# A change to a kernel

A Trainium2 kernel in Tile for eight cores. Each change is traced through the code before it is run; then its result is given, and at the end why.

## The inputs

From the reference program:

~~~python
D_MODEL = 2048
BATCH = 1
SEQ = 1024
DEPTH = 1
MIX_WIDTH = D_MODEL
LRU_WIDTH = MIX_WIDTH // 2
LRU_BLOCKS = 8
LRU_BLOCK_DIM = LRU_WIDTH // LRU_BLOCKS
CONV_WIDTH = 4
LRU_C = 8.0
ATT_WIDTH = MIX_WIDTH - LRU_WIDTH
ATT_HEADS = 8
HEAD_DIM = ATT_WIDTH // ATT_HEADS
KV_LATENT = 256
IDX_HEADS = 16
IDX_DIM = 64
INDEX_TOPK = 256
Q_BLOCK = 128
REL_BUCKETS = 32
REL_MAX_DIST = 128
EPS = 1e-6
IN_SIZES = (
    LRU_WIDTH,
    LRU_WIDTH,
    ATT_HEADS * HEAD_DIM,
    KV_LATENT,
    ATT_WIDTH,
    IDX_HEADS * IDX_DIM,
    IDX_DIM,
    IDX_HEADS,
)
IN_COLS = sum(IN_SIZES)
IN_SPLITS = tuple(int(v) for v in np.cumsum(IN_SIZES)[:-1])
kernel_name = "hymba_rglru_dsa_hybrid"
_drawn_inputs = setup_float32
def setup_float32(seed: int = 0) -> dict:
    key = jax.random.key(0)
    ks = jax.random.split(key, 20)
    f32 = jnp.float32
    nrm = lambda k, shape, scale: jax.random.normal(k, shape, f32) * scale
    a0 = jax.random.uniform(ks[9], (DEPTH, LRU_WIDTH), f32, 0.9, 0.999)
    s0 = a0 ** (1.0 / LRU_C)
    lam = jnp.log(s0) - jnp.log1p(-s0)
    return {
        "x": nrm(ks[0], (BATCH, SEQ, D_MODEL), 1.0),
        "norm_g": 1.0 + nrm(ks[1], (DEPTH, D_MODEL), 0.02),
        "w_in": nrm(ks[2], (DEPTH, D_MODEL, IN_COLS), D_MODEL ** -0.5),
        "conv_w": nrm(ks[3], (DEPTH, CONV_WIDTH, LRU_WIDTH), CONV_WIDTH ** -0.5),
        "conv_b": nrm(ks[4], (DEPTH, LRU_WIDTH), 0.01),
        "lru_wa": nrm(ks[5], (DEPTH, LRU_BLOCKS, LRU_BLOCK_DIM, LRU_BLOCK_DIM), LRU_BLOCK_DIM ** -0.5),
        "lru_ba": nrm(ks[6], (DEPTH, LRU_WIDTH), 0.01),
        "lru_wx": nrm(ks[7], (DEPTH, LRU_BLOCKS, LRU_BLOCK_DIM, LRU_BLOCK_DIM), LRU_BLOCK_DIM ** -0.5),
        "lru_bx": nrm(ks[8], (DEPTH, LRU_WIDTH), 0.01),
        "lru_lambda": lam,
        "ckv_norm_g": 1.0 + nrm(ks[10], (DEPTH, KV_LATENT), 0.02),
        "idx_k_norm_g": 1.0 + nrm(ks[11], (DEPTH, IDX_DIM), 0.02),
        "idx_k_norm_b": nrm(ks[12], (DEPTH, IDX_DIM), 0.01),
        "w_uk": nrm(ks[13], (DEPTH, ATT_HEADS, HEAD_DIM, KV_LATENT), HEAD_DIM ** -0.5),
        "w_uv": nrm(ks[14], (DEPTH, ATT_HEADS, KV_LATENT, HEAD_DIM), KV_LATENT ** -0.5),
        "w_out": nrm(ks[15], (DEPTH, MIX_WIDTH, D_MODEL), MIX_WIDTH ** -0.5),
        "rel_bias": nrm(ks[16], (REL_BUCKETS, ATT_HEADS), 0.5),
        "final_norm_g": 1.0 + nrm(ks[17], (D_MODEL,), 0.02),
    }
def setup_float32(seed=0):
    import zlib
    import numpy as np
    out = dict(_drawn_inputs(seed))
    spreads = {}
    factors = {'norm_g': 4.841,
     'conv_b': 10.77,
     'lru_ba': 64.0,
     'lru_bx': 64.0,
     'ckv_norm_g': 8.0,
     'idx_k_norm_g': 8.0,
     'idx_k_norm_b': 8.0,
     'final_norm_g': 8.002}
    for name, (base, spread) in spreads.items():
        noise = np.random.default_rng([zlib.crc32(name.encode()), seed]).standard_normal(out[name].shape)
        drawn = base * np.exp(spread * noise) if base else spread * noise
        out[name] = __import__('jax').numpy.asarray(drawn.astype(out[name].dtype))
    for name, factor in factors.items():
        out[name] = (out[name] * factor).astype(out[name].dtype)
    return out
def setup_inputs():
    return {k: jnp.asarray(v).astype(jnp.bfloat16) for k, v in setup_float32(0).items()}
~~~

## The kernel

This version passes the check below. Lines that stand in the diff are not repeated here, as marked.

~~~python
import math
from contextlib import ExitStack
import ml_dtypes
import numpy as np
import concourse.bass as bass
from concourse import mybir
F32 = mybir.dt.float32
BF = mybir.dt.bfloat16
H16 = mybir.dt.float16
A = mybir.AluOpType
ACT = mybir.ActivationFunctionType
NEG = -1.0e30
EPS = 1e-6
# ... lines 14 to 19 stand in the diff
        "conv_w": (None, None, SHARD),
        "conv_b": (None, SHARD),
        "lru_wa": (None, SHARD, None, None),
        "lru_ba": (None, SHARD),
        "lru_wx": (None, SHARD, None, None),
        "lru_bx": (None, SHARD),
        "lru_lambda": (None, SHARD),
    }
def _t5_bucket(dist):
    n = np.maximum(dist, 0)
    nf = np.maximum(n, 1).astype(np.float32)
    large = 16 + (np.log(nf / np.float32(16)) / np.float32(math.log(8.0)) * np.float32(16)).astype(np.int32)
    return np.where(n < 16, n, np.minimum(large, 31))
def _tables():
    bf = ml_dtypes.bfloat16
    i = np.arange(128)
    tbl = np.zeros((15, 128, 128), np.float32)
    for dlt in range(15):
        dd = dlt - 7
        tbl[dlt] = np.where(8 * i[None, :] + dd <= 8 * i[:, None], 0.0, NEG)
    m = np.arange(256)
    oh = np.zeros((32, 15, 256), np.float32)
    for dlt in range(15):
        b = _t5_bucket(8 * (127 - m) - (dlt - 7))
        oh[b, dlt, m] = 1.0
    st = np.zeros((8, 128, 8), np.float32)
    for j in range(8):
        n = (8 * i + j + 1).astype(np.float64)
        st[j, :, 0] = 1.0 / n
        st[j, :, 1] = -np.sqrt(np.maximum(TOPK - 1, 0) / np.maximum(n - TOPK + 1, 1)) - 1e-3
        st[j, :, 2] = np.sqrt(np.maximum(n - TOPK, 0) / TOPK) + 1e-3
        st[j, :, 3] = np.where(n <= TOPK, -1.0e29, 0.0)
    return tbl.astype(bf), oh.reshape(32, 15 * 256).astype(bf), st
def kernel(tc, ins, outs, dbg=None):
    nc = tc.nc
    pid = nc.partition_id()
    G = [list(range(8))]
    x, w_in = ins["x"][0], ins["w_in"][0]
    out = outs[0][0]
    tbl_np, oh_np, st_np = _tables()
    tbl_d = nc.inline_tensor(tbl_np, name="c_tbl")
    oh_d = nc.inline_tensor(oh_np, name="c_oh")
    st_d = nc.inline_tensor(st_np, name="c_st")
    id_d = nc.inline_tensor(np.eye(128, dtype=np.float32), name="c_id")
    fl_d = nc.inline_tensor(np.eye(128)[::-1].astype(ml_dtypes.bfloat16), name="c_fl")
    v_d = nc.dram_tensor("v_bias", [8, 8, 256], BF)
    def dump(name, ap):
        if dbg is not None and name in dbg:
            nc.sync.dma_start(out=dbg[name][:, :], in_=ap)
    with ExitStack() as es:
        P = es.enter_context(tc.tile_pool(name="sb", bufs=1))
        PS = es.enter_context(tc.psum_pool(name="ps", bufs=1))
        def t(shape, dt, name, tag=None, bufs=1):
            return P.tile(shape, dt, name=name, tag=tag or name, bufs=bufs)
        def big(name):
            return PS.tile([128, 1024], F32, name=name, tag="big", bufs=3)
# ... lines 76 to 197 stand in the diff
        k_all = k_allf[:, :, 0:128].bitcast(BF)
        qi_src = t([128, 8, 2, 128], BF, "qi_src", tag="qix", bufs=2)
        qi_all = t([128, 8, 2, 128], BF, "qi_all", tag="qix", bufs=2)
        c_src = t([128, 512], H16, "c_src")
        c_all = t([128, 8, 512], H16, "c_all")
        q_src = t([128, 8, 128], H16, "q_src", tag="s2", bufs=4)
        q_all = t([128, 8, 128], H16, "q_all")
        gb_src = t([128, 8, 128], H16, "gb_src", tag="s2", bufs=4)
# ... lines 206 to 275 stand in the diff
            for half in range(2):
                rs = slice(4 * half, 4 * half + 4)
                cs = slice(512 * half, 512 * half + 512)
                for n, (a, b) in enumerate(((0, 0), (1, 0), (0, 1))):
                    for ps, pr in ((pa, slice(0, 64)), (pb, slice(64, 128))):
                        TE.matmul(ps[:, cs], lhsT=qi_all[pr, s, a, :], rhs=k_all[pr, rs, 128 * b:128 * b + 128],
# ... lines 282 to 291 stand in the diff
        for k in range(K16):
# ... lines 293 to 299 stand in the diff
        V.tensor_tensor(xa[:, 3:1027].rearrange("p (i r) -> p r i", r=8), p_xa, rr_il, A.mult)
        xc = LR("xc")
        V.tensor_scalar(xc[:], xa[:, 0:1024], lru_s[:, 0:1], lru_s[:, 4:5], A.mult, A.add)
        for jj in range(1, 4):
            V.scalar_tensor_tensor(xc[:], xa[:, jj:jj + 1024], lru_s[:, jj:jj + 1], xc[:], A.mult, A.add)
        xch = t([128, 1024], H16, "xch", tag="s2", bufs=4)
        AC.copy(xch[:], xc[:])
        p_ga = proj(2, "p_ga")
        ga = LR("ga")
        V.tensor_tensor(ga[:].rearrange("p (i r) -> p r i", r=8), p_ga, rr_il, A.mult)
        p_gb = proj(3, "p_gb")
        gb = LR("gb")
        V.tensor_tensor(gb[:].rearrange("p (r i) -> p r i", r=8), p_gb, rr_il, A.mult)
        thb = LR("thb")
        AC.activation(thb[:], gb[:], ACT.Tanh, scale=0.5)
        V.scalar_tensor_tensor(thb[:], thb[:], 1.0, gb[:], A.add, A.mult)
        AC.activation(gb_src[:].rearrange("p r i -> p (r i)"), thb[:], ACT.Copy, scale=0.5)
        inc = cc.remote_dma_broadcast_einops(gb_all[:], gb_src[:], remote_sem=cc.sems[4], rearrange="R p S f -> S p R f")
        cc.wait_inc(cc.sems[4], inc, acquire=[gb_all[:]])
        th = []
        for n in range(2):
            pg_ = big(f"p_gate{n}")
            for h in range(2):
                TE.matmul(pg_[:, 512 * h:512 * h + 512], lhsT=wax[:, n, :], rhs=xch[:, 512 * h:512 * h + 512], start=True, stop=True)
            tt = LR(f"th{n}")
            AC.activation(tt[:], pg_[:], ACT.Tanh, bias=hba[:, n:n + 1], scale=0.5)
            th.append(tt)
        av = LR("av")
        AC.activation(av[:], th[0][:], ACT.Exp, bias=nsp4[:], scale=nsp4[:])
        AC.activation(th[0][:], th[0][:], ACT.Tanh, bias=sp4[:], scale=sp4[:])
        om = LR("om")
        V.tensor_tensor(om[:], av[:], av[:], A.mult)
        V.scalar_tensor_tensor(om[:], om[:], 1.0, th[0][:], A.add, A.mult)
        V.scalar_tensor_tensor(th[1][:], th[1][:], 1.0, xc[:], A.add, A.mult)
        AC.activation(om[:], om[:], ACT.Sqrt, scale=0.25)
        V.memset(om[:, 0:1], 0.5)
        V.tensor_tensor(th[1][:], th[1][:], om[:], A.mult)
        hs = LR("hs")
        V.tensor_tensor_scan(hs[:], av[:], th[1][:], 0.0, A.mult, A.add)
        tha = LR("tha")
        AC.activation(tha[:], ga[:], ACT.Tanh, scale=0.5)
        V.scalar_tensor_tensor(tha[:], tha[:], 1.0, ga[:], A.add, A.mult)
        V.scalar_tensor_tensor(ya_src[:].rearrange("p s i -> p i s"), tha[:].rearrange("p (i s) -> p i s", s=8), 0.5,
                               hs[:].rearrange("p (i s) -> p i s", s=8), A.mult, A.mult)
        inc = cc.remote_dma_broadcast_einops(ya_all[:], ya_src[:], remote_sem=cc.sems[5], rearrange="R p S f -> S p R f")
        cc.wait_inc(cc.sems[5], inc, acquire=[ya_all[:]])
        qabs = t([128, 8, 2, 128], H16, "qabs")
        L = t([128, 8, 1024], F32, "L", tag="bigA")
        for h in range(8):
            pq = small(f"pq{h}", (128, 2, 128))
            for ct in range(2):
                TE.matmul(pq[:, ct, :], lhsT=w_uk[:, h, ct * 128:ct * 128 + 128], rhs=q_all[:, h, :], start=True, stop=True)
            AC.activation(qabs[:, h, :, :], pq[:], ACT.Copy, scale=128 ** -0.5)
            bh = t([128, 8, 128], BF, f"bh{h}", tag="s2", bufs=4)
            src = bass.AP(v_d, h * 2048, [[1, 128], [256, 8], [1, 128]])
            nc.sync.dma_start(out=bh[:], in_=src)
            pl = big(f"pl{h}")
            for half in range(2):
                for ct in range(2):
                    TE.matmul(pl[:, 512 * half:512 * half + 512], lhsT=qabs[:, h, ct, :],
# ... lines 360 to 436 stand in the diff
                    TE.matmul(po[:, ct, :], lhsT=c_all[:, r, ct * 128:ct * 128 + 128], rhs=pT[:, r, :], start=(r == 0), stop=(r == 7))
            oT = t([128, 2, 128], H16, f"oT{h}", tag="oT", bufs=2)
            V.tensor_copy(oT[:], po[:])
            py = small(f"py{h}", (128, 128))
            for ct in range(2):
# ... lines 442 to 455 stand in the diff
        fr = t([128, 1], F32, "fr")
        V.tensor_reduce(fr[:], fs[:], mybir.AxisListType.X, A.add)
        V.tensor_scalar(fr[:], fr[:], 1.0 / D, EPS, A.mult, A.add)
        PO.tensor_tensor(fr[:], fr[:], nhalf[:], A.pow)
        o_src = t([128, 4, 512], BF, "o_src", tag="o4")
        for c4 in range(4):
            V.scalar_tensor_tensor(o_src[:, c4, :], xres2[c4 // 2][:, 512 * (c4 % 2):512 * (c4 % 2) + 512], fr[:], gfin[:, 512 * c4:512 * c4 + 512], A.mult, A.mult)
        o_big = t([128, 4, 8, 512], BF, "o_big", tag="bigA")
        o_all = [o_big[:, c4] for c4 in range(4)]
        cc_cm.__exit__(None, None, None)
        ov = out.rearrange("(i r) c -> i r c", r=8)
        with tc.collective(replica_groups=G, shared_outs=[o_big[:]], sems=4) as c2_:
            for c4 in range(4):
                inc = c2_.remote_dma_broadcast_einops(o_all[c4], o_src[:, c4, :], remote_sem=c2_.sems[c4], repeat="R p f -> S p R f")
                c2_.wait_inc(c2_.sems[c4], inc, acquire=[o_all[c4]])
                (nc.sync, nc.scalar)[c4 % 2].dma_start(out=ov[:, :, 512 * c4:512 * c4 + 512], in_=o_all[c4])
~~~

## The check

Each version is built for the chip and then run in the instruction-level simulator with its race detector on. The run must end, and the outputs must be finite and agree with the reference within bounds. A version can fail by a data race, a semaphore race, a deadlock, NaN or inf, wrong values, a read of memory that it has not written, or a refusal by the build. The simulator fills memory that was never written with NaN and refuses most reads of bytes that still belong to an earlier tile. Tile gives a tile its slot at its first write; tiles of one tag take their slots in the order in which the code first writes them, while other ready work may be reordered; a deadlock over slots is found when the kernel is built. The race detector takes semaphore waits and drains, with what follows from them, as order. Queue order serves between TensorE's matmuls and transposes, except in the row-tile case below; on another engine it does not order a compute instruction's write after an earlier compute instruction's read, whatever the distance. It also counts as data races, when nothing orders them, two engines on one PSUM bank and 32-partition quadrant, reads included; two matmuls from different row tiles of one tiling mode into one bank and quadrant; and two Pool instructions in which different Q7 cores both read or both write the same 16 partitions, the cores being counted from each operand's start partition. A wait on an engine's compute instruction covers its earlier compute instructions. Most reads of SBUF or PSUM bytes last written under another tensor's name are refused, padding included.

## Change 1, to the kernel above

~~~diff
--- before.py
+++ after.py
@@ -14,6 +14,7 @@
 S, D, K16 = 1024, 2048, 16
 TOPK = 256
 ROUNDS = 8
+NS4 = 6
 SHARD = ("core_a", "core_b", "hbm")
 def input_shard_spec():
     return {
@@ -76,122 +77,23 @@
         def small(name, shape=(128, 512), dt=F32):
             return PS.tile(list(shape), dt, name=name, tag="small", bufs=2)
         V, AC, PO, TE = nc.vector, nc.scalar, nc.gpsimd, nc.tensor
+        xT = t([128, K16, S], BF, "xT", tag="bigA")
+        wv = w_in.rearrange("(k p) c -> p k c", p=128)
+        x_own = t([128, D], BF, "x_own")
+        idf = t([128, 128], F32, "idf")
+        flip = t([128, 128], BF, "flip")
         g16 = t([16, 128], BF, "g16")
-        PO.dma_start(out=g16[:], in_=ins["norm_g"][0].rearrange("(k p) -> k p", p=128))
-        idf = t([128, 128], F32, "idf")
-        PO.dma_start(out=idf[:], in_=id_d[:, :])
-        flip = t([128, 128], BF, "flip")
-        PO.dma_start(out=flip[:], in_=fl_d[:, :])
         rows8 = t([8, 128], BF, "rows8")
-        PO.dma_start(out=rows8[0:4, :], in_=ins["conv_w"][0])
-        PO.dma_start(out=rows8[4:5, :], in_=ins["conv_b"][:, :])
-        PO.dma_start(out=rows8[5:6, :], in_=ins["lru_ba"][:, :])
-        PO.dma_start(out=rows8[6:7, :], in_=ins["lru_bx"][:, :])
-        PO.dma_start(out=rows8[7:8, :], in_=ins["lru_lambda"][:, :])
-        xT = t([128, K16, S], BF, "xT", tag="bigA")
-        for k in range(K16):
-            nc.sync.dma_start_transpose(out=xT[:, k, :], in_=x[:, k * 128:(k + 1) * 128])
-        wv = w_in.rearrange("(k p) c -> p k c", p=128)
-        wA = []
-        for c in range(4):
-            w = t([128, 4, 464], BF, f"wA{c}", tag="s4w", bufs=16)
-            ks = slice(4 * c, 4 * c + 4)
-            AC.dma_start(out=w[:, :, 0:128], in_=wv[:, ks, bass.ds(pid * 128 + 4352, 128)])
-            AC.dma_start(out=w[:, :, 128:208], in_=wv[:, ks, 5376:5456])
-            AC.dma_start(out=w[:, :, 208:464], in_=wv[:, ks, 3072:3328])
-            wA.append(w)
-        x_own = t([128, D], BF, "x_own")
-        AC.dma_start(out=x_own[:], in_=x.rearrange("(i j) d -> i j d", j=8)[:, bass.ds(pid, 1), :].rearrange("i j d -> i (j d)"))
-        wB = []
-        for c in range(4):
-            w = t([128, 4, 512], BF, f"wB{c}", tag="s4w", bufs=16)
-            ks = slice(4 * c, 4 * c + 4)
-            for n, off in enumerate((2048, 0, 1024, 3328)):
-                AC.dma_start(out=w[:, :, 128 * n:128 * n + 128], in_=wv[:, ks, bass.ds(pid * 128 + off, 128)])
-            wB.append(w)
         cb = t([128, 8, 128], BF, "cb")
-        PO.dma_start(out=cb[:], in_=tbl_d[bass.ds(7 - pid, 8), :, :].rearrange("r q i -> q r i"))
         st = t([128, 8], F32, "st")
-        PO.dma_start(out=st[:], in_=st_d[bass.ds(pid, 1), :, :].rearrange("j q c -> q (j c)"))
-        oh = [t([32, 1920], BF, f"oh{n}", tag="s4", bufs=6) for n in range(2)]
-        for n in range(2):
-            PO.dma_start(out=oh[n][:], in_=oh_d[:, 1920 * n:1920 * n + 1920])
+        oh = [t([32, 1920], BF, f"oh{n}", tag="s4", bufs=NS4) for n in range(2)]
         relb = t([32, 8], BF, "relb")
-        PO.dma_start(out=relb[:], in_=ins["rel_bias"][:, :])
         gck = t([128, 256], BF, "gck")
-        PO.dma_start(out=gck[:], in_=ins["ckv_norm_g"][:, :].partition_broadcast(128) if False else ins["ckv_norm_g"][0].partition_broadcast(128))
-        gik = t([128, 64], BF, "gik")
-        PO.dma_start(out=gik[:], in_=ins["idx_k_norm_g"][0].partition_broadcast(128))
-        bik = t([128, 64], BF, "bik")
-        PO.dma_start(out=bik[:], in_=ins["idx_k_norm_b"][0].partition_broadcast(128))
+        gik = t([128, 2, 64], BF, "gik")
+        bik = t([128, 2, 64], BF, "bik")
         wax = t([128, 2, 128], BF, "wax")
-        PO.dma_start(out=wax[:, 0, :], in_=ins["lru_wa"][0, 0])
-        PO.dma_start(out=wax[:, 1, :], in_=ins["lru_wx"][0, 0])
         w_uk = t([128, 8, 256], BF, "w_uk")
-        PO.dma_start(out=w_uk[:], in_=ins["w_uk"][0].rearrange("h d c -> d h c"))
         w_uv = t([128, 8, 2, 128], BF, "w_uv")
-        PO.dma_start(out=w_uv[:], in_=ins["w_uv"][0].rearrange("h (t c) d -> c h t d", c=128))
-        idh = t([128, 128], H16, "idh")
-        V.tensor_copy(idh[:], idf[:])
-        idb = t([128, 128], BF, "idb")
-        V.tensor_copy(idb[:], idf[:])
-        ones = t([128, 128], F32, "ones")
-        V.memset(ones[:], 1.0)
-        nhalf = t([128, 1], F32, "nhalf")
-        V.memset(nhalf[:], -0.5)
-        phalf = t([128, 1], F32, "phalf")
-        V.memset(phalf[:], 0.5)
-        pg = small("pg", (128, 16), BF)
-        TE.transpose(pg[:], g16[:], idb[0:16, 0:16])
-        gT = t([128, 16], F32, "gT")
-        V.tensor_copy(gT[:], pg[:])
-        pr8 = small("pr8", (128, 8), BF)
-        TE.transpose(pr8[:], rows8[:], idb[0:8, 0:8])
-        lru_s = t([128, 8], F32, "lru_s")
-        V.tensor_copy(lru_s[:], pr8[:])
-        hba = t([128, 2], F32, "hba")
-        V.tensor_scalar(hba[:], lru_s[:, 5:7], 0.5, None, A.mult)
-        sp4 = t([128, 1], F32, "sp4")
-        AC.activation(sp4[:], lru_s[:, 7:8], ACT.Softplus, scale=-1.0)
-        V.tensor_scalar(sp4[:], sp4[:], 4.0, None, A.mult)
-        nsp4 = t([128, 1], F32, "nsp4")
-        V.tensor_scalar(nsp4[:], sp4[:], -1.0, None, A.mult)
-        vb = [t([8, 1920], BF, f"vb{n}", tag="s4", bufs=6) for n in range(2)]
-        for n in range(8):
-            pv = small(f"pv{n}", (8, 480))
-            TE.matmul(pv[:], lhsT=relb[:], rhs=oh[n // 4][:, 480 * (n % 4):480 * (n % 4) + 480], start=True, stop=True)
-            AC.copy(vb[n // 4][:, 480 * (n % 4):480 * (n % 4) + 480], pv[:])
-        v_all = nc.dram_tensor("v_all", [8, 15 * 256], BF)
-        for n in range(2):
-            nc.sync.dma_start(out=v_all[:, 1920 * n:1920 * n + 1920], in_=vb[n][:])
-        nc.sync.dma_start(out=v_d[:, :, :].rearrange("h a m -> h (a m)"), in_=v_all[:, bass.ds((7 - pid) * 256, 2048)])
-        W16 = [t([128, 4, 464], H16, f"W16_{c}", tag="s4w", bufs=16) for c in range(4)]
-        Wlo = t([128, K16, 208], BF, "Wlo", tag="Wlo")
-        W2 = [t([128, 4, 512], H16, f"W2_{c}", tag="s4w", bufs=16) for c in range(4)]
-        p_qi = big("p_qi")
-        p_sh = small("p_sh")
-        for k in range(K16):
-            w = wA[k // 4]
-            V.tensor_scalar(W16[k // 4][:, k % 4, :], w[:, k % 4, :], gT[:, k:k + 1], None, A.mult)
-            V.scalar_tensor_tensor(Wlo[:, k, :], w[:, k % 4, 0:208], gT[:, k:k + 1], W16[k // 4][:, k % 4, 0:208], A.mult, A.subtract)
-            own = xT[:, k, bass.ds(pid, 128, step=8)]
-            for h in range(2):
-                ts = slice(512 * h, 512 * h + 512)
-                TE.matmul(p_qi[:, ts], lhsT=W16[k // 4][:, k % 4, 0:128], rhs=xT[:, k, ts], start=(k == 0), stop=False)
-                TE.matmul(p_qi[:, ts], lhsT=Wlo[:, k, 0:128], rhs=xT[:, k, ts], start=False, stop=(k == K16 - 1))
-            TE.matmul(p_sh[:, 0:336], lhsT=own, rhs=W16[k // 4][:, k % 4, 128:464], start=(k == 0), stop=False)
-            TE.matmul(p_sh[:, 0:80], lhsT=own, rhs=Wlo[:, k, 128:208], start=False, stop=(k == K16 - 1))
-        junk = t([128, D], BF, "junk", tag="o4")
-        ssx = t([128, 1], F32, "ssx")
-        AC.activation(junk[:], x_own[:], ACT.Square, accum_out=ssx[:])
-        msx = t([128, 1], F32, "msx")
-        V.tensor_scalar(msx[:], ssx[:], 1.0 / D, EPS, A.mult, A.add)
-        rstd = t([128, 1], F32, "rstd")
-        PO.tensor_tensor(rstd[:], msx[:], nhalf[:], A.pow)
-        dg = t([128, 128], F32, "dg")
-        V.tensor_scalar(dg[:], idf[:], rstd[:], None, A.mult)
-        p_rr = small("p_rr", (128, 128))
-        TE.matmul(p_rr[:], lhsT=ones[:], rhs=dg[:], start=True, stop=True)
         k_srcf = t([128, 256], F32, "k_src")
         k_src = k_srcf[:, 0:128].bitcast(BF)
         k_allf = t([128, 8, 256], F32, "k_all")
@@ -206,70 +108,165 @@
         gb_all = t([128, 8, 128], H16, "gb_all")
         ya_src = t([128, 8, 128], H16, "ya_src", tag="s2", bufs=4)
         ya_all = t([128, 8, 128], H16, "ya_all")
-        AC.copy(k_srcf[:, 128:256], p_rr[:])
-        for d in (k_allf, qi_all, c_all, q_all, gb_all, ya_all):
-            V.tensor_copy(d[:].rearrange("p r f -> p (r f)")[:, 0:16] if len(d.shape) == 3 else d[:, 0, 0, 0:16], xT[:, :, 0])
-        cc_cm = tc.collective(replica_groups=G, shared_outs=[k_allf[:], qi_all[:], c_all[:], q_all[:], gb_all[:], ya_all[:]], sems=6)
-        cc = cc_cm.__enter__()
-        kst = t([128, 4], F32, "kst")
-        ksq = t([128, 64], F32, "ksq")
-        AC.activation(ksq[:], p_sh[:, 0:64], ACT.Copy, accum_out=kst[:, 0:1])
-        V.tensor_scalar(kst[:, 1:2], kst[:, 0:1], 1.0 / 64, None, A.mult)
-        kc = t([128, 64], F32, "kc")
-        V.tensor_scalar(kc[:], p_sh[:, 0:64], kst[:, 1:2], None, A.subtract)
-        AC.activation(ksq[:], kc[:], ACT.Square, accum_out=kst[:, 2:3])
-        emsx = t([128, 1], F32, "emsx")
-        V.tensor_scalar(emsx[:], msx[:], EPS, None, A.mult)
-        kr = t([128, 1], F32, "kr")
-        V.tensor_scalar(kr[:], kst[:, 2:3], 1.0 / 64, emsx[:], A.mult, A.add)
-        PO.tensor_tensor(kr[:], kr[:], nhalf[:], A.pow)
-        kn = t([128, 2, 64], F32, "kn")
-        V.scalar_tensor_tensor(kn[:, 0, :], kc[:], kr[:], gik[:], A.mult, A.mult)
-        V.tensor_tensor(kn[:, 0, :], kn[:, 0, :], bik[:], A.add)
-        V.tensor_copy(kn[:, 1, :], kn[:, 0, :])
-        p_kT = small("p_kT", (128, 128))
-        TE.transpose(p_kT[:], kn[:].rearrange("p a b -> p (a b)"), idf[:])
-        V.tensor_copy(k_src[:, 0:128], p_kT[:])
-        V.tensor_tensor(k_src[:, 128:256], p_kT[:], k_src[:, 0:128], A.subtract)
-        wab = t([128, 16], F32, "wab")
-        wsg = t([128, 16], F32, "wsg")
-        AC.activation(wab[:], p_sh[:, 64:80], ACT.Abs)
-        AC.activation(wsg[:], p_sh[:, 64:80], ACT.Sign)
-        for h in range(2):
-            src = p_qi[:, 512 * h:512 * h + 512].rearrange("p (i s) -> p s i", s=8)
-            AC.copy(qi_src[:, :, 0, 64 * h:64 * h + 64], src)
-            V.tensor_tensor(qi_src[:, :, 1, 64 * h:64 * h + 64], src, qi_src[:, :, 0, 64 * h:64 * h + 64], A.subtract)
-        inc = cc.remote_dma_broadcast_einops(k_allf[:], k_srcf[:], remote_sem=cc.sems[0], repeat="R p f -> S p R f")
-        cc.wait_inc(cc.sems[0], inc, acquire=[k_allf[:]])
-        inc = cc.remote_dma_broadcast_einops(
-            qi_all[:].rearrange("p r a b -> p r (a b)"), qi_src[:].rearrange("p r a b -> p r (a b)"),
-            remote_sem=cc.sems[1], rearrange="R p S f -> S p R f")
-        cc.wait_inc(cc.sems[1], inc, acquire=[qi_all[:]])
-        cst = t([128, 2], F32, "cst")
-        AC.activation(junk[:, 0:256], p_sh[:, 80:336], ACT.Square, accum_out=cst[:, 0:1])
-        V.tensor_scalar(cst[:, 1:2], cst[:, 0:1], 1.0 / 256, emsx[:], A.mult, A.add)
-        PO.tensor_tensor(cst[:, 1:2], cst[:, 1:2], nhalf[:], A.pow)
-        V.scalar_tensor_tensor(c_src[:, 0:256], p_sh[:, 80:336], cst[:, 1:2], gck[:], A.mult, A.mult)
-        p_cT = small("p_cT", (128, 2, 128), H16)
-        for ct in range(2):
-            TE.transpose(p_cT[:, ct, :], c_src[:, ct * 128:ct * 128 + 128], idh[:])
-        V.tensor_copy(c_src[:, 256:512], p_cT[:].rearrange("p a b -> p (a b)"))
-        inc = cc.remote_dma_broadcast_einops(c_all[:], c_src[:], remote_sem=cc.sems[2], repeat="R p f -> S p R f")
-        cc.wait_inc(cc.sems[2], inc, acquire=[c_all[:]])
-        rr_il = k_allf[:, :, 128:256]
-        def proj(n, name):
-            ps = big(name)
+        idh = t([128, 128], H16, "idh")
+        idb = t([128, 128], BF, "idb")
+        ones = t([128, 128], F32, "ones")
+        nhalf = t([128, 1], F32, "nhalf")
+        phalf = t([128, 1], F32, "phalf")
+        gT = t([128, 16], F32, "gT")
+        lru_s = t([128, 8], F32, "lru_s")
+        hba = t([128, 2], F32, "hba")
+        sp4 = t([128, 1], F32, "sp4")
+        nsp4 = t([128, 1], F32, "nsp4")
+        Wlo = t([128, K16, 208], BF, "Wlo", tag="Wlo")
+        junk = t([128, D], BF, "junk", tag="o4")
+        wA = [t([128, 4, 464], BF, f"wA{c}", tag="s4w", bufs=16) for c in range(4)]
+        W16 = [t([128, 4, 464], H16, f"W16_{c}", tag="s4w", bufs=16) for c in range(4)]
+        wB = [t([128, K16, 128], BF, f"wB{n}", tag="s4w", bufs=16) for n in range(4)]
+        W2 = [t([128, K16, 128], H16, f"W2_{n}", tag="s4w", bufs=16) for n in range(4)]
+        SY = nc.sync
+        E = mybir.EngineType
+        with tc.manual_schedule(engines={E.PE, E.DVE, E.Activation, E.Pool, E.SP}):
+            PO.dma_start(out=g16[:], in_=ins["norm_g"][0].rearrange("(k p) -> k p", p=128))
+            PO.dma_start(out=idf[:], in_=id_d[:, :])
+            def load_xT(k):
+                SY.dma_start_transpose(out=xT[:, k, :], in_=x[:, k * 128:(k + 1) * 128])
+            for c in range(4):
+                ks = slice(4 * c, 4 * c + 4)
+                SY.dma_start(out=wA[c][:, :, 0:128], in_=wv[:, ks, bass.ds(pid * 128 + 4352, 128)])
+                load_xT(4 * c)
+                SY.dma_start(out=wA[c][:, :, 128:208], in_=wv[:, ks, 5376:5456])
+                SY.dma_start(out=wA[c][:, :, 208:464], in_=wv[:, ks, 3072:3328])
+                for k in range(4 * c + 1, 4 * c + 4):
+                    load_xT(k)
+                if c == 1:
+                    SY.dma_start(out=x_own[:], in_=x.rearrange("(i j) d -> i j d", j=8)[:, bass.ds(pid, 1), :].rearrange("i j d -> i (j d)"))
+            PO.dma_start(out=gck[:], in_=ins["ckv_norm_g"][0].partition_broadcast(128))
+            for a in range(2):
+                PO.dma_start(out=gik[:, a, :], in_=ins["idx_k_norm_g"][0].partition_broadcast(128))
+                PO.dma_start(out=bik[:, a, :], in_=ins["idx_k_norm_b"][0].partition_broadcast(128))
+            PO.dma_start(out=rows8[0:4, :], in_=ins["conv_w"][0])
+            PO.dma_start(out=rows8[4:5, :], in_=ins["conv_b"][:, :])
+            PO.dma_start(out=rows8[5:6, :], in_=ins["lru_ba"][:, :])
+            PO.dma_start(out=rows8[6:7, :], in_=ins["lru_bx"][:, :])
+            PO.dma_start(out=rows8[7:8, :], in_=ins["lru_lambda"][:, :])
+            PO.dma_start(out=st[:], in_=st_d[bass.ds(pid, 1), :, :].rearrange("j q c -> q (j c)"))
+            PO.dma_start(out=relb[:], in_=ins["rel_bias"][:, :])
+            for n, off in enumerate((2048, 0, 1024, 3328)):
+                SY.dma_start(out=wB[n][:], in_=wv[:, :, bass.ds(pid * 128 + off, 128)])
+                if n == 0:
+                    SY.dma_start(out=cb[:], in_=tbl_d[bass.ds(7 - pid, 8), :, :].rearrange("r q i -> q r i"))
+            for n in range(2):
+                SY.dma_start(out=oh[n][:], in_=oh_d[:, 1920 * n:1920 * n + 1920])
+            SY.dma_start(out=w_uk[:], in_=ins["w_uk"][0].rearrange("h d c -> d h c"))
+            SY.dma_start(out=flip[:], in_=fl_d[:, :])
+            SY.dma_start(out=wax[:, 0, :], in_=ins["lru_wa"][0, 0])
+            SY.dma_start(out=wax[:, 1, :], in_=ins["lru_wx"][0, 0])
+            SY.dma_start(out=w_uv[:], in_=ins["w_uv"][0].rearrange("h (t c) d -> c h t d", c=128))
+            V.memset(ones[:], 1.0)
+            V.memset(nhalf[:], -0.5)
+            V.memset(phalf[:], 0.5)
+            V.tensor_copy(idb[:], idf[:])
+            pg = small("pg", (128, 16), BF)
+            TE.transpose(pg[:], g16[:], idb[0:16, 0:16])
+            V.tensor_copy(gT[:], pg[:])
+            V.tensor_copy(idh[:], idf[:])
+            p_qi = big("p_qi")
+            p_sh = small("p_sh")
             for k in range(K16):
-                if n == 0:
-                    V.tensor_scalar(W2[k // 4][:, k % 4, :], wB[k // 4][:, k % 4, :], gT[:, k:k + 1], None, A.mult)
+                w = wA[k // 4]
+                wk, w16, wl = w[:, k % 4, :], W16[k // 4][:, k % 4, :], Wlo[:, k, :]
+                V.tensor_scalar(w16, wk, gT[:, k:k + 1], None, A.mult)
+                V.scalar_tensor_tensor(wl, wk[:, 0:208], gT[:, k:k + 1], w16[:, 0:208], A.mult, A.subtract)
+                own = xT[:, k, bass.ds(pid, 128, step=8)]
+                TE.matmul(p_sh[:, 0:336], lhsT=own, rhs=w16[:, 128:464], start=(k == 0), stop=False)
+                TE.matmul(p_sh[:, 0:80], lhsT=own, rhs=wl[:, 128:208], start=False, stop=(k == K16 - 1))
                 for h in range(2):
-                    TE.matmul(ps[:, 512 * h:512 * h + 512], lhsT=W2[k // 4][:, k % 4, 128 * n:128 * n + 128], rhs=xT[:, k, 512 * h:512 * h + 512],
-                              start=(k == 0), stop=(k == K16 - 1))
-            return ps[:].rearrange("p (i r) -> p r i", r=8)
-        p_q = proj(0, "p_q")
-        V.tensor_tensor(q_src[:], p_q, rr_il, A.mult)
-        inc = cc.remote_dma_broadcast_einops(q_all[:], q_src[:], remote_sem=cc.sems[3], rearrange="R p S f -> S p R f")
-        cc.wait_inc(cc.sems[3], inc, acquire=[q_all[:]])
+                    ts = slice(512 * h, 512 * h + 512)
+                    TE.matmul(p_qi[:, ts], lhsT=w16[:, 0:128], rhs=xT[:, k, ts], start=(k == 0), stop=False)
+                for h in range(2):
+                    ts = slice(512 * h, 512 * h + 512)
+                    TE.matmul(p_qi[:, ts], lhsT=wl[:, 0:128], rhs=xT[:, k, ts], start=False, stop=(k == K16 - 1))
+            ssx = t([128, 1], F32, "ssx")
+            msx = t([128, 1], F32, "msx")
+            emsx = t([128, 1], F32, "emsx")
+            rstd = t([128, 1], F32, "rstd")
+            dg = t([128, 128], F32, "dg")
+            AC.activation(junk[:], x_own[:], ACT.Square, accum_out=ssx[:])
+            V.tensor_scalar(msx[:], ssx[:], 1.0 / D, EPS, A.mult, A.add)
+            V.tensor_scalar(emsx[:], msx[:], EPS, None, A.mult)
+            PO.tensor_tensor(rstd[:], msx[:], nhalf[:], A.pow)
+            V.tensor_scalar(dg[:], idf[:], rstd[:], None, A.mult)
+            for d in (k_allf, qi_all, c_all, q_all, gb_all, ya_all):
+                PO.tensor_copy(d[:].rearrange("p r f -> p (r f)")[:, 0:16] if len(d.shape) == 3 else d[:, 0, 0, 0:16], xT[:, :, 0])
+            cc_cm = tc.collective(replica_groups=G, shared_outs=[k_allf[:], qi_all[:], c_all[:], q_all[:], gb_all[:], ya_all[:]], sems=6)
+            cc = cc_cm.__enter__()
+            def prep(n):
+                for k in range(K16):
+                    V.tensor_scalar(W2[n][:, k, :], wB[n][:, k, :], gT[:, k:k + 1], None, A.mult)
+            def proj_part(n, ps, k0, k1):
+                for k in range(k0, k1):
+                    for h in range(2):
+                        TE.matmul(ps[:, 512 * h:512 * h + 512], lhsT=W2[n][:, k, :], rhs=xT[:, k, 512 * h:512 * h + 512],
+                                  start=(k == 0), stop=(k == K16 - 1))
+            def proj(n, name):
+                ps = big(name)
+                proj_part(n, ps, 0, K16)
+                return ps[:].rearrange("p (i r) -> p r i", r=8)
+            bst = t([128, 6], F32, "bst")
+            bag = t([128, 2], F32, "bag")
+            kr = t([128, 2], F32, "kr")
+            kn = t([128, 2, 64], F32, "kn")
+            cst = t([128, 2], F32, "cst")
+            p_rr = small("p_rr", (128, 128))
+            TE.matmul(p_rr[:], lhsT=ones[:], rhs=dg[:], start=True, stop=True)
+            V.tensor_copy(k_srcf[:, 128:256], p_rr[:])
+            V.bn_stats(bst[:], p_sh[:, 0:64])
+            V.bn_aggr(bag[:], bst[:])
+            V.tensor_scalar(kr[:, 0:1], bag[:, 1:2], emsx[:], None, A.add)
+            PO.tensor_tensor(kr[:, 1:2], kr[:, 0:1], nhalf[:], A.pow)
+            qiv = [p_qi[:, 512 * h:512 * h + 512].rearrange("p (i s) -> p s i", s=8) for h in range(2)]
+            AC.copy(qi_src[:, :, 0, 0:64], qiv[0])
+            AC.copy(qi_src[:, :, 0, 64:128], qiv[1])
+            for a in range(2):
+                V.tensor_scalar(kn[:, a, :], p_sh[:, 0:64], bag[:, 0:1], kr[:, 1:2], A.subtract, A.mult)
+            V.tensor_tensor(kn[:], kn[:], gik[:], A.mult)
+            V.tensor_tensor(kn[:], kn[:], bik[:], A.add)
+            p_kT = small("p_kT", (128, 128))
+            TE.transpose(p_kT[:], kn[:].rearrange("p a b -> p (a b)"), idf[:])
+            V.tensor_tensor(qi_src[:, :, 1, 0:64], qiv[0], qi_src[:, :, 0, 0:64], A.subtract)
+            V.tensor_copy(k_src[:, 0:128], p_kT[:])
+            V.tensor_tensor(k_src[:, 128:256], p_kT[:], k_src[:, 0:128], A.subtract)
+            V.tensor_tensor(qi_src[:, :, 1, 64:128], qiv[1], qi_src[:, :, 0, 64:128], A.subtract)
+            inc = cc.remote_dma_broadcast_einops(k_allf[:], k_srcf[:], remote_sem=cc.sems[0], repeat="R p f -> S p R f")
+            cc.wait_inc(cc.sems[0], inc, acquire=[k_allf[:]])
+            inc = cc.remote_dma_broadcast_einops(
+                qi_all[:].rearrange("p r a b -> p r (a b)"), qi_src[:].rearrange("p r a b -> p r (a b)"),
+                remote_sem=cc.sems[1], rearrange="R p S f -> S p R f")
+            cc.wait_inc(cc.sems[1], inc, acquire=[qi_all[:]])
+            wab = t([128, 16], F32, "wab")
+            wsg = t([128, 16], F32, "wsg")
+            AC.activation(wab[:], p_sh[:, 64:80], ACT.Abs)
+            AC.activation(wsg[:], p_sh[:, 64:80], ACT.Sign)
+            AC.activation(junk[:, 0:256], p_sh[:, 80:336], ACT.Square, accum_out=cst[:, 0:1])
+            prep(0)
+            V.tensor_scalar(cst[:, 1:2], cst[:, 0:1], 1.0 / 256, emsx[:], A.mult, A.add)
+            PO.tensor_tensor(cst[:, 0:1], cst[:, 1:2], nhalf[:], A.pow)
+            p_q = big("p_q")
+            proj_part(0, p_q, 0, 8)
+            V.scalar_tensor_tensor(c_src[:, 0:256], p_sh[:, 80:336], cst[:, 0:1], gck[:], A.mult, A.mult)
+            p_cT = small("p_cT", (128, 2, 128), H16)
+            for ct in range(2):
+                TE.transpose(p_cT[:, ct, :], c_src[:, ct * 128:ct * 128 + 128], idh[:])
+            V.tensor_copy(c_src[:, 256:512], p_cT[:].rearrange("p a b -> p (a b)"))
+            inc = cc.remote_dma_broadcast_einops(c_all[:], c_src[:], remote_sem=cc.sems[2], repeat="R p f -> S p R f")
+            cc.wait_inc(cc.sems[2], inc, acquire=[c_all[:]])
+            rr_il = k_allf[:, :, 128:256]
+            proj_part(0, p_q, 8, K16)
+            prep(1)
+            V.tensor_tensor(q_src[:], p_q[:].rearrange("p (i r) -> p r i", r=8), rr_il, A.mult)
+            inc = cc.remote_dma_broadcast_einops(q_all[:], q_src[:], remote_sem=cc.sems[3], rearrange="R p S f -> S p R f")
+            cc.wait_inc(cc.sems[3], inc, acquire=[q_all[:]])
         acc = t([128, 1024], F32, "acc")
         for s in range(8):
             pa, pb = big(f"sa{s}"), big(f"sb{s}")
@@ -282,10 +279,62 @@
                                   start=(n == 0), stop=(n == 2))
             for e, ps in ((0, pa), (1, pb)):
                 hh = 2 * s + e
-                R = t([128, 1024], F32, f"R{hh}", tag="s4", bufs=6)
+                R = t([128, 1024], F32, f"R{hh}", tag="s4", bufs=NS4)
                 AC.activation(R[:], ps[:], ACT.Relu, scale=wab[:, hh:hh + 1])
                 prev = cb[:].rearrange("p a b -> p (a b)") if hh == 0 else acc[:]
                 V.scalar_tensor_tensor(acc[:], R[:], wsg[:, hh:hh + 1], prev, A.mult, A.add)
+        cm = t([128, 1024], BF, "cm", tag="s2", bufs=4)
+        V.tensor_scalar(cm[:], cb[:].rearrange("p a b -> p (a b)"), -1.0, None, A.is_ge)
+        ksum = t([128, 2], F32, "ksum")
+        M = t([128, 1024], F32, "M", tag="s4", bufs=NS4)
+        V.scalar_tensor_tensor(M[:], acc[:], 1.0, cm[:], A.mult, A.mult, accum_out=ksum[:, 0:1])
+        AC.activation(junk[:, 0:1024], M[:], ACT.Square, accum_out=ksum[:, 1:2])
+        sc = t([128, 16], F32, "sc")
+        mu, ex2, sg, lo, hi, w0, t1, t2, c2, w1, c1 = (sc[:, n:n + 1] for n in range(11))
+        V.tensor_scalar(mu, ksum[:, 0:1], st[:, 0:1], None, A.mult)
+        V.tensor_scalar(ex2, ksum[:, 1:2], st[:, 0:1], None, A.mult)
+        V.tensor_tensor(sg, mu, mu, A.mult)
+        V.tensor_tensor(sg, ex2, sg, A.subtract)
+        V.tensor_scalar(sg, sg, 0.0, None, A.max)
+        PO.tensor_tensor(sg, sg, phalf[:], A.pow)
+        V.scalar_tensor_tensor(w1, mu, -1.0, mu, A.mult, A.max)
+        V.tensor_scalar(w1, w1, 2e-3, None, A.mult)
+        V.scalar_tensor_tensor(lo, sg, st[:, 1:2], mu, A.mult, A.add)
+        V.tensor_tensor(lo, lo, w1, A.subtract)
+        V.scalar_tensor_tensor(hi, sg, st[:, 2:3], mu, A.mult, A.add)
+        V.tensor_tensor(hi, hi, w1, A.add)
+        V.tensor_tensor(w0, hi, lo, A.subtract)
+        ctj = t([128, 1024], BF, "ctj", tag="s2", bufs=4)
+        ctk = t([128, 1024], BF, "ctk", tag="s2", bufs=4)
+        for rd in range(ROUNDS):
+            V.tensor_scalar(w0, w0, 1.0 / 3, None, A.mult)
+            V.scalar_tensor_tensor(t2, w0, 2.0, lo, A.mult, A.add)
+            V.tensor_tensor(t1, lo, w0, A.add)
+            AC.activation(ctk[:], acc[:], ACT.Sign, bias=t2, scale=-1.0, accum_out=c2)
+            V.tensor_scalar(ctj[:], acc[:], t1, 0.0, A.is_ge, A.add, accum_out=c1)
+            V.tensor_scalar(c1, c1, TOPK - 0.5, w0, A.is_ge, A.mult)
+            V.tensor_tensor(lo, lo, c1, A.add)
+            V.tensor_scalar(c2, c2, 1024.5 - 2 * TOPK, w0, A.is_le, A.mult)
+            V.tensor_tensor(lo, lo, c2, A.add)
+        V.tensor_tensor(hi, lo, w0, A.add)
+        V.tensor_scalar(ctj[:], acc[:], hi, 0.0, A.is_ge, A.add, accum_out=c1)
+        Sl = t([128, 1024], F32, "Sl", tag="s4", bufs=NS4)
+        V.tensor_scalar(Sl[:], acc[:], lo, None, A.subtract)
+        V.scalar_tensor_tensor(M[:], acc[:], hi, Sl[:], A.is_lt, A.mult)
+        m8 = t([128, 8], F32, "m8")
+        V.max(m8[:], M[:])
+        V.tensor_scalar(m8[:], m8[:], 0.0, None, A.max)
+        io8 = t([128, 8], F32, "io8")
+        for n in range(8):
+            V.memset(io8[:, n:n + 1], float(n + 1))
+        V.tensor_scalar(c1, c1, -1.0, float(TOPK), A.mult, A.add)
+        V.tensor_scalar(c1, c1, 1.0, 8.0, A.max, A.min)
+        oneh = t([128, 8], F32, "oneh")
+        th_ = t([128, 1], F32, "theta")
+        V.scalar_tensor_tensor(oneh[:], io8[:], c1, m8[:], A.is_equal, A.mult, accum_out=th_[:])
+        V.tensor_tensor(th_[:], th_[:], st[:, 3:4], A.add)
+        mb = t([128, 1024], BF, "mb")
+        V.tensor_scalar(mb[:], Sl[:], th_[:], NEG, A.is_lt, A.mult)
         gfin = t([128, D], BF, "gfin", tag="Wlo")
         nc.sync.dma_start(out=gfin[:], in_=ins["final_norm_g"][:].partition_broadcast(128))
         w_out = []
@@ -293,7 +342,25 @@
             w = t([128, D], BF, f"wo{k}", tag="s4w", bufs=16)
             nc.sync.dma_start(out=w[:], in_=ins["w_out"][0][128 * k:128 * k + 128, :])
             w_out.append(w)
-        LR = lambda name, dt=F32: t([128, 1024], dt, name, tag="s4", bufs=6)
+        vb = [t([8, 1920], BF, f"vb{n}", tag="s4", bufs=NS4) for n in range(2)]
+        for n in range(8):
+            pv = small(f"pv{n}", (8, 480))
+            TE.matmul(pv[:], lhsT=relb[:], rhs=oh[n // 4][:, 480 * (n % 4):480 * (n % 4) + 480], start=True, stop=True)
+            V.tensor_copy(vb[n // 4][:, 480 * (n % 4):480 * (n % 4) + 480], pv[:])
+        v_all = nc.dram_tensor("v_all", [8, 15 * 256], BF)
+        for n in range(2):
+            nc.sync.dma_start(out=v_all[:, 1920 * n:1920 * n + 1920], in_=vb[n][:])
+        nc.sync.dma_start(out=v_d[:, :, :].rearrange("h a m -> h (a m)"), in_=v_all[:, bass.ds((7 - pid) * 256, 2048)])
+        prep(2)
+        prep(3)
+        pr8 = small("pr8", (128, 8), BF)
+        TE.transpose(pr8[:], rows8[:], idb[0:8, 0:8])
+        V.tensor_copy(lru_s[:], pr8[:])
+        V.tensor_scalar(hba[:], lru_s[:, 5:7], 0.5, None, A.mult)
+        AC.activation(sp4[:], lru_s[:, 7:8], ACT.Softplus, scale=-1.0)
+        V.tensor_scalar(sp4[:], sp4[:], 4.0, None, A.mult)
+        V.tensor_scalar(nsp4[:], sp4[:], -1.0, None, A.mult)
+        LR = lambda name, dt=F32: t([128, 1024], dt, name, tag="s4", bufs=NS4)
         p_xa = proj(1, "p_xa")
         xa = t([128, 1027], F32, "xa", tag="xa")
         V.memset(xa[:, 0:3], 0.0)
@@ -360,77 +427,32 @@
                               rhs=c_all[:, 4 * half:4 * half + 4, 256 + 128 * ct:384 + 128 * ct], start=(ct == 0), stop=False)
                 TE.matmul(pl[:, 512 * half:512 * half + 512], lhsT=flip[:], rhs=bh[:, 4 * half:4 * half + 4, :], start=False, stop=True)
             (AC.copy if h % 2 else V.tensor_copy)(L[:, h, :], pl[:])
-        cm = t([128, 1024], BF, "cm", tag="s2", bufs=4)
-        V.tensor_scalar(cm[:], cb[:].rearrange("p a b -> p (a b)"), -1.0, None, A.is_ge)
-        ksum = t([128, 2], F32, "ksum")
-        M = t([128, 1024], F32, "M", tag="s4", bufs=6)
-        V.scalar_tensor_tensor(M[:], acc[:], 1.0, cm[:], A.mult, A.mult, accum_out=ksum[:, 0:1])
-        AC.activation(junk[:, 0:1024], M[:], ACT.Square, accum_out=ksum[:, 1:2])
-        sc = t([128, 16], F32, "sc")
-        mu, ex2, sg, lo, hi, w0, t1, t2, c2, w1, c1 = (sc[:, n:n + 1] for n in range(11))
-        V.tensor_scalar(mu, ksum[:, 0:1], st[:, 0:1], None, A.mult)
-        V.tensor_scalar(ex2, ksum[:, 1:2], st[:, 0:1], None, A.mult)
-        V.tensor_tensor(sg, mu, mu, A.mult)
-        V.tensor_tensor(sg, ex2, sg, A.subtract)
-        V.tensor_scalar(sg, sg, 0.0, None, A.max)
-        PO.tensor_tensor(sg, sg, phalf[:], A.pow)
-        V.scalar_tensor_tensor(w1, mu, -1.0, mu, A.mult, A.max)
-        V.tensor_scalar(w1, w1, 2e-3, None, A.mult)
-        V.scalar_tensor_tensor(lo, sg, st[:, 1:2], mu, A.mult, A.add)
-        V.tensor_tensor(lo, lo, w1, A.subtract)
-        V.scalar_tensor_tensor(hi, sg, st[:, 2:3], mu, A.mult, A.add)
-        V.tensor_tensor(hi, hi, w1, A.add)
-        V.tensor_tensor(w0, hi, lo, A.subtract)
-        ctj = t([128, 1024], BF, "ctj", tag="s2", bufs=4)
-        ctk = t([128, 1024], BF, "ctk", tag="s2", bufs=4)
-        for rd in range(ROUNDS):
-            V.tensor_scalar(w0, w0, 1.0 / 3, None, A.mult)
-            V.scalar_tensor_tensor(t2, w0, 2.0, lo, A.mult, A.add)
-            V.tensor_tensor(t1, lo, w0, A.add)
-            AC.activation(ctk[:], acc[:], ACT.Sign, bias=t2, scale=-1.0, accum_out=c2)
-            V.tensor_scalar(ctj[:], acc[:], t1, 0.0, A.is_ge, A.add, accum_out=c1)
-            V.tensor_scalar(c1, c1, TOPK - 0.5, w0, A.is_ge, A.mult)
-            V.tensor_tensor(lo, lo, c1, A.add)
-            V.tensor_scalar(c2, c2, 1024.5 - 2 * TOPK, w0, A.is_le, A.mult)
-            V.tensor_tensor(lo, lo, c2, A.add)
-        V.tensor_tensor(hi, lo, w0, A.add)
-        V.tensor_scalar(ctj[:], acc[:], hi, 0.0, A.is_ge, A.add, accum_out=c1)
-        Sl = t([128, 1024], F32, "Sl", tag="xa")
-        V.tensor_scalar(Sl[:], acc[:], lo, None, A.subtract)
-        V.scalar_tensor_tensor(M[:], acc[:], hi, Sl[:], A.is_lt, A.mult)
-        m8 = t([128, 8], F32, "m8")
-        V.max(m8[:], M[:])
-        V.tensor_scalar(m8[:], m8[:], 0.0, None, A.max)
-        io8 = t([128, 8], F32, "io8")
-        for n in range(8):
-            V.memset(io8[:, n:n + 1], float(n + 1))
-        V.tensor_scalar(c1, c1, -1.0, float(TOPK), A.mult, A.add)
-        V.tensor_scalar(c1, c1, 1.0, 8.0, A.max, A.min)
-        oneh = t([128, 8], F32, "oneh")
-        th_ = t([128, 1], F32, "theta")
-        V.scalar_tensor_tensor(oneh[:], io8[:], c1, m8[:], A.is_equal, A.mult, accum_out=th_[:])
-        V.tensor_tensor(th_[:], th_[:], st[:, 3:4], A.add)
-        mb = t([128, 1024], BF, "mb")
-        V.tensor_scalar(mb[:], Sl[:], th_[:], NEG, A.is_lt, A.mult)
+        xres2 = [t([128, 1024], F32, f"xres{n}", tag="s4", bufs=NS4) for n in range(2)]
+        def out_half(half, src):
+            for cc4 in range(4):
+                po = small(f"pout{half}{cc4}")
+                for k in range(8):
+                    TE.matmul(po[:], lhsT=src[:, k, :], rhs=w_out[8 * half + k][:, 512 * cc4:512 * cc4 + 512], start=(k == 0), stop=(k == 7))
+                xr = xres2[cc4 // 2][:, 512 * (cc4 % 2):512 * (cc4 % 2) + 512]
+                V.tensor_tensor(xr, po[:], x_own[:, 512 * cc4:512 * cc4 + 512] if half == 0 else xr, A.add)
+        out_half(0, ya_all)
         dump("acc", acc[:]); dump("mb", mb[:]); dump("L0", L[:, 0, :])
         yb = t([128, 8, 128], H16, "yb", tag="q_all")
         for h in range(8):
-            LM = t([128, 1024], F32, f"LM{h}", tag="s4", bufs=6)
+            LM = t([128, 1024], F32, f"LM{h}", tag="s4", bufs=NS4)
             mx = t([128, 1], F32, f"mx{h}", tag="mx", bufs=4)
-            V.tensor_tensor_reduce(LM[:], L[:, h, :], mb[:], 1.0, -3.0e38, A.add, A.max, mx[:])
-            V.tensor_scalar(mx[:], mx[:], -1.0, None, A.mult)
+            V.tensor_tensor_reduce(LM[:], L[:, h, :], mb[:], -1.0, 3.0e38, A.add, A.min, mx[:])
             prT = t([128, 2, 8, 128], H16, f"pr{h}", tag="qix", bufs=2)
             pr, pT = prT[:, 0], prT[:, 1]
             z = t([128, 1], F32, f"z{h}", tag="z", bufs=4)
-            AC.activation(pr.rearrange("p a b -> p (a b)"), LM[:], ACT.Exp, bias=mx[:], accum_out=z[:])
+            AC.activation(pr.rearrange("p a b -> p (a b)"), LM[:], ACT.Exp, bias=mx[:], scale=-1.0, accum_out=z[:])
             V.reciprocal(z[:], z[:])
             dz = t([128, 128], H16, f"dz{h}", tag="dz", bufs=2)
             V.tensor_scalar(dz[:], idh[:], z[:], None, A.mult)
             pp = big(f"pp{h}")
             for r in range(8):
                 TE.matmul(pp[:, 128 * r:128 * r + 128], lhsT=pr[:, r, :], rhs=dz[:], start=True, stop=True)
-            V.tensor_copy(pT[:, 0:4, :].rearrange("p a b -> p (a b)"), pp[:, 0:512])
-            AC.copy(pT[:, 4:8, :].rearrange("p a b -> p (a b)"), pp[:, 512:1024])
+            AC.copy(pT.rearrange("p a b -> p (a b)"), pp[:])
             po = small(f"po{h}", (128, 2, 128))
             for ct in range(2):
                 for r in range(8):
@@ -442,14 +464,7 @@
                 TE.matmul(py[:], lhsT=w_uv[:, h, ct, :], rhs=oT[:, ct, :], start=(ct == 0), stop=(ct == 1))
             V.tensor_tensor(yb[:, h, :], py[:], gb_all[:, h, :], A.mult)
         dump("ya", ya_all[:].rearrange("p a b -> p (a b)")); dump("yb", yb[:].rearrange("p a b -> p (a b)"))
-        xres2 = [t([128, 1024], F32, f"xres{n}", tag="s4", bufs=6) for n in range(2)]
-        for half, src in ((0, ya_all), (1, yb)):
-            for cc4 in range(4):
-                po = small(f"pout{half}{cc4}")
-                for k in range(8):
-                    TE.matmul(po[:], lhsT=src[:, k, :], rhs=w_out[8 * half + k][:, 512 * cc4:512 * cc4 + 512], start=(k == 0), stop=(k == 7))
-                xr = xres2[cc4 // 2][:, 512 * (cc4 % 2):512 * (cc4 % 2) + 512]
-                V.tensor_tensor(xr, po[:], x_own[:, 512 * cc4:512 * cc4 + 512] if half == 0 else xr, A.add)
+        out_half(1, yb)
         fs = t([128, 4], F32, "fs")
         for c4 in range(4):
             AC.activation(junk[:, 0:512], xres2[c4 // 2][:, 512 * (c4 % 2):512 * (c4 % 2) + 512], ACT.Square, accum_out=fs[:, c4:c4 + 1])
~~~

### Trace

1. Hunks in order.
 - Hunk 1: `NS4 = 6`, the `s4` depth as a name.
 - Hunk 2 (setup): tiles are created early. `wB`/`W2` become four `[128, K16, 128]` tiles each, one per projection, in tag `s4w` (bufs=16). `gik`/`bik` become `[128, 2, 64]`. `tc.manual_schedule` holds loads, index projection, normalisation, `prep(0)`, `prep(1)` and the first four broadcasts (sems 0-3). The bias block and the `lru_s` block leave this place.
 - Hunk 3 (still manual): `bn_stats`/`bn_aggr` replace the hand statistics; the collective seeds move to Pool.
 - - Hunk 4: `R` uses NS4; the top-k search moves up, with `Sl` now in `s4`; `gfin` and `w_out` loads now come after it.
 - Hunk 5: after the `w_out` loads come `vb`, `v_d`, `prep(2)`, `prep(3)`, `pr8`.
 - Hunk 6: `xres2`/`out_half(0, ya_all)` move ahead of the attention loop; the max becomes a negated min; `pT` is copied by ACT alone.
 - Hunk 7: `out_half(1, yb)`.

2. `wB`/`W2` contents. `wv[:, :, bass.ds(pid * 128 + off, 128)]` is `[128, 16, 128]`, with offsets 2048, 0, 1024, 3328 for n = 0..3. The old columns `128 * n` used the same offsets, so projection n reads the same weights. Bytes per tile: 16·128·2 = 4096, as 4·512·2 was. The slot size of `s4w` stays at 4096 (`wo` is 2048·2).

3. PSUM `small`, two slots, in first-write order: `pg` slot 0, `p_sh` slot 1, `p_rr` slot 0 after the `gT` copy, `p_kT` slot 0 after `k_srcf[:, 128:256]` is copied, `p_cT` slot 0 after both `p_kT` readers. `p_sh` lives until the `c_src` write. The `p_cT` transposes read `c_src`, so they follow; slot 0 serves them. `big`, three slots: `p_qi`, `p_q`, then `sa0` and `sb0`; `sb0` takes the slot of `p_qi` after the `qi_src` subtracts. No cycle here.

4. Manual order on the queues. TE: the `pg` transpose, index loop, `p_rr`, `p_kT`, `proj_part(0, p_q, 0, 8)`, `p_cT`, then k 8..15. V: `prep(0)` precedes the `c_src` write, whose inputs are `cst` from Pool, `p_sh` and the loaded `gck`; `p_cT` waits on V, and V waits on nothing later in TE. All cores send k, qi, c, q in one order, so the four waits close one after another.

5. `s4` (6 slots). Order: `oh0`, `oh1`, `R0..R15`, `M`, `Sl`, `vb0`, `vb1`, then the LR tiles. `oh0` and `oh1` hold two until the `pv` matmuls, so the R tiles rotate in four. At `vb`, the held tiles are `oh0`, `oh1`, perhaps `M`, `Sl`; two slots remain for `vb0`, `vb1`. The R tiles are freed by the accumulate on V. The LR peak is `xc`, `ga`, `th0`, `th1`, `av`, `om` = 6; `hs` comes after `th0` and `xc` have had their last reads. `xres0`, `xres1` then hold two and `LM` has four. This tag closes.

6. `s2` (4 slots): `q_src`, `cm`, `ctj`, `ctk`, then `xch`, `gb_src`, `ya_src`, `bh`. `xch` needs one release: `cm` after the `M` product, or `q_src` after its send. It closes.

7. `s4w` (16 slots), by first write in code order:
 - `wA0..3` and `wB0..3` by SP DMA: 8 slots.
 - `W16_0..3` by `V.tensor_scalar(w16, wk, ...)`: 12.
 - `W2_0` by `prep(0)`: 13. `W2_1` by `prep(1)`: 14.
 - `wo0..wo15` by `nc.sync.dma_start(out=w[:], in_=ins["w_out"]...)` in `for k in range(K16)`: 16 tiles.
 - `W2_2` by `prep(2)`, `W2_3` by `prep(3)`, which the text places after the `w_out` loop.
 Creating `W2[2]` early gives it no slot; the first write does. So the `wo` tiles come before `W2_2` and `W2_3`. In the passing kernel all `W2` writes sat in `proj(0)`, ahead of `w_out`.

8. Can all sixteen `wo` tiles find slots? Two are free: `wo0`, `wo1`. Releases that do not need `prep(2)`:
 - `wA0..3`: last read in the index loop, 4 slots, so `wo2..wo5`.
 - `W16_0..3`: last read by the same loop's matmuls, 4 slots, so `wo6..wo9`.
 - `wB0`: last read in `prep(0)`; `wB1`: last read in `prep(1)`; `wo10`, `wo11`.
 - `W2_0`: last read in `proj_part(0, p_q, 8, K16)`; `wo12`.
 - `W2_1`: last read in `proj(1, "p_xa")`; at best `wo13`.
 Total 2 + 4 + 4 + 2 + 1 + 1 = 14. The two slots left belong to `wB2` and `wB3`, loaded in the manual block by `SY.dma_start(out=wB[n][:], ...)` and read by `prep(2)` and `prep(3)` only.

9. Following `wo14`: it needs the slot of `wB2` or `wB3`. `wB2` is released after `V.tensor_scalar(W2[2][:, k, :], wB[2][:, k, :], ...)` for k = 0..15. That instruction's output `W2_2` needs its own `s4w` slot, and its turn comes after `wo15`. The `wo` tiles, in turn, are released only by `out_half`. `out_half(0, ya_all)` needs `ya_all`, built from `ga` (`proj(2)`, reading `W2_2`); `wo8..wo15` wait on `out_half(1, yb)` at the end. So `wo14` waits on `prep(2)`, and `prep(2)` waits on a slot behind `wo14` and `wo15`. The cycle does not depend on timing.

10. Could reordering break it? If the writes of `prep(2)` and `prep(3)` came ahead of `wo0`, `W2_2` and `W2_3` would take slots 15 and 16 and all would fit. But tiles of one tag are first written in code order, even where other ready work moves; so V's readiness does not help, and the wait of `W2_2` stands. Could `p_xa` at least run? It reads `W2_1` only, and that was already counted; 14 remains the bound.

11. Remaining places.
 - `V.tensor_tensor_reduce(LM, L, mb, -1.0, 3.0e38, A.add, A.min, mx)` read as scaling the sum by -1 gives -(L+mb), with minimum = -max; `Exp` with `scale=-1.0` and `bias=mx` gives exp(L+mb-max). Values agree.
 - `bag[:, 1:2]` as the variance replaces the sum of squares over 64; `emsx` is added as before.
 - Pool seeds read `xT` in SBUF and write SBUF, all from partition 0, so each Q7 core keeps its own 16 partitions; the Trainium skill bars Pool from PSUM, and no Pool operand here is PSUM.
 - `qi_src` and `qi_all` fill `qix`'s two slots; `prT` comes after both are read.
 - `gfin` reuses the `Wlo` tag after the index loop.
 - SBUF growth is 128 bytes each for `gik` and `bik`, a little for `bst` and `bag`, against 512 bytes freed by `ksq` and `kc`.

12. Weighing. No race, value or legality fault was found in the other places. The slot cycle in `s4w` is certain on every schedule: `wo14` needs `wB2` freed, `wB2` is freed by `prep(2)`, and `W2_2` queues behind `wo15`. Such a cycle is met while the kernel is being built, before any run. The forecast is a deadlock over slots.

Verdict before the run: it deadlocks (chance of passing: 4 in 100).

### Result

The version deadlocked.

~~~text
concourse.bass_interp.DeadlockException: Deadlock detected!
Tile wo14_799 (needed by I-800, InstDMACopy from kernel.py::343) is waiting for a slot of tag 's4w' of pool 'sb' (bufs=16); all of that tag's slots are held by wB2_158, wB3_159, wo0_771, wo10_791, wo11_793, wo12_795, wo13_797, wo1_773, wo2_775, wo3_777, wo4_779, wo5_781, wo6_783, wo7_785, wo8_787, wo9_789.
If the tiles on a line above must be live at the same time, raise bufs= for their tag or give some of them another tag.
Core 0, ins I-802, InstDMACopy from kernel.py::343 deadlocked waiting for instruction I-800, InstDMACopy from kernel.py::343 to start in instruction I-802
Core 0, ins I-832, InstTensorScalarPtr from kernel.py::206 deadlocked waiting for instruction I-802, InstDMACopy from kernel.py::343 to start in instruction I-832
Core 0, ins I-833, InstTensorScalarPtr from kernel.py::206 deadlocked waiting for instruction I-802, InstDMACopy from kernel.py::343 to start in instruction I-833
Core 0, ins I-840, InstTensorScalarPtr from kernel.py::206 deadlocked waiting for instructi
~~~

## Trying a fix

Steps 8 and 9 found this: `wo14` waits while `wB2`, `wB3` and `wo0` to `wo13` hold the 16 slots of `s4w`; the `prep` writes I-832 and I-833 wait on I-802. A repair must first-write `W2[2]` and `W2[3]` before the `w_out` tiles.

~~~diff
--- before.py
+++ after.py
@@ -336,4 +336,6 @@
         mb = t([128, 1024], BF, "mb")
         V.tensor_scalar(mb[:], Sl[:], th_[:], NEG, A.is_lt, A.mult)
+        prep(2)
+        prep(3)
         gfin = t([128, D], BF, "gfin", tag="Wlo")
         nc.sync.dma_start(out=gfin[:], in_=ins["final_norm_g"][:].partition_broadcast(128))
@@ -352,6 +354,4 @@
             nc.sync.dma_start(out=v_all[:, 1920 * n:1920 * n + 1920], in_=vb[n][:])
         nc.sync.dma_start(out=v_d[:, :, :].rearrange("h a m -> h (a m)"), in_=v_all[:, bass.ds((7 - pid) * 256, 2048)])
-        prep(2)
-        prep(3)
         pr8 = small("pr8", (128, 8), BF)
         TE.transpose(pr8[:], rows8[:], idb[0:8, 0:8])
~~~

Now wA, W16, wB and W2 fill exactly sixteen slots. Twelve are freed by the index loop and the four `prep` calls, and `W2_0` by `p_q`; `wo13` to `wo15` follow `p_xa`, `p_ga` and `p_gb`. If the `vb` stores sit behind `wo15`, those three projections still fit in `big` without a new `s4` slot. The remaining risk is a fault in the manual block or the negated reduction that the deadlock hid. Chance of passing: 84 in 100.

The patched version passed the check.

The pass confirms that first-writing `W2_2` and `W2_3` ahead of `wo0` breaks the slot cycle; the patched version was not run on a chip. The patch cures the fault. It keeps the manual schedule, the earlier top-k search and the per-projection weight tiles, and gives up only the place of `prep(2)` and `prep(3)` after the `vb` block. The same two calls could also stand earlier, after `prep(1)`. The sentence before the patch, that a repair must first-write both tiles before the `w_out` tiles, is too strict: the two writes have to come only while `s4w` can still give them slots, and, as the message says, more `bufs` or another tag would also break the cycle where SBUF has room.

## Why change 1 failed

Tag `s4w` has 16 slots, and a tile takes its slot at its first write, in code order within a tag. So a tile written after a loop over the same tag cannot supply the release that the loop itself needs. Before the change, `proj(0)` wrote all of `W2` ahead of the `w_out` loop, and every holder's last reader could run without `w_out`.

On a chip. The build stops while the instructions are being ordered, so no program exists and nothing reaches a chip.

The trace in hindsight. Steps 7 to 9 decided the case and hold, and step 10 named the order that the patched version uses: with `W2_2` and `W2_3` first, 4 + 4 + 4 + 4 = 16 releases serve sixteen `wo` tiles.

Three side remarks are wrong. Step 1 puts the new `wB` and `W2` tiles and the `tc.manual_schedule` block in hunk 2, but the diff has them in hunk 3. Step 4 has four waits closing one after another, but `cc.wait_inc` as used here holds no engine and makes this core's later accesses to the acquired buffer wait for its count, so the sending order does not order the waits. Step 6 lists `ctj` before `ctk`, but the code writes `ctk` first. None of these touches `s4w`.

Step 11 read the -1.0 of `tensor_tensor_reduce` as a scale on the sum before the minimum. The patched version keeps that line and passes, so its values agree within the check's bounds. The same pass met no fault in `s4`, `s2`, `qix`, `bn_stats` or the Pool seeds.

To carry over. When a change moves a tile's first write past a loop that loads other tiles of the same tag, count the slots that are free or come free without that write. If the loop needs more, the order cannot complete; here the missing two were held by the moved writes' own inputs.
